# A change to a kernel

A Trainium2 kernel in raw Bass. Each change is traced through the code before it is run; then its result is given, and at the end why.

## The inputs

From the reference program:

~~~python
D_MODEL = 1024
BATCH = 1
SEQ = 256
DEPTH = 1
DEC_BATCH = 1
DEC_SEQ = 2048
PAST_LEN = 512
GRID_W = 64
H_RET = 4
HD_RET = 128
W_RET = H_RET * HD_RET
H_ML = 4
HD_ML = 128
W_ML = H_ML * HD_ML
MIX_W = W_RET + W_ML
N_DIR = 2
IN_COLS = 4 * W_RET + 4 * W_ML + 2 * N_DIR * H_ML
D_FF = 4 * D_MODEL
CHUNK = 128
CONV_W = 3
EPS = 1e-6
ROPE_BASE = 10000.0
F32 = jnp.float32
kernel_name = 'bidir_retention_mlstm_hybrid_dit_step'
_drawn_inputs = setup_inputs
def setup_inputs(seed: int = 0) -> dict:
    key = jax.random.key(seed)
    ks = jax.random.split(key, 26)
    def nrm(k, shape, s):
        return jax.random.normal(k, shape, F32) * s
    hidx = jnp.arange(H_RET, dtype=F32)
    gam = 1.0 - 2.0 ** (-5.0 - hidx)
    base_logit = jnp.log(gam) - jnp.log1p(-gam)
    f_bias = jnp.linspace(3.0, 6.0, H_ML, dtype=F32)
    i_b = nrm(ks[16], (DEPTH, N_DIR, 1, H_ML), 0.1)
    f_b = f_bias + nrm(ks[17], (DEPTH, N_DIR, 1, H_ML), 0.1)
    return {
        'x_prompt': nrm(ks[0], (BATCH, SEQ, D_MODEL), 1.0),
        'x_sample': nrm(ks[1], (DEC_BATCH, DEC_SEQ, D_MODEL), 1.0),
        'state_ret': nrm(ks[2], (DEC_BATCH, DEPTH, N_DIR, H_RET, HD_RET, HD_RET), 0.5),
        'state_mlstm_C': nrm(ks[3], (DEC_BATCH, DEPTH, N_DIR, H_ML, HD_ML, HD_ML), 0.5),
        'state_mlstm_n': nrm(ks[4], (DEC_BATCH, DEPTH, N_DIR, H_ML, HD_ML), 0.5),
        'state_mlstm_m': nrm(ks[5], (DEC_BATCH, DEPTH, N_DIR, H_ML), 0.5),
        'c': nrm(ks[6], (DEC_BATCH, D_MODEL), 1.0),
        'c_ctx': nrm(ks[7], (D_MODEL,), 1.0),
        'w_ada': nrm(ks[8], (DEPTH, D_MODEL, 6 * D_MODEL), 0.5 * D_MODEL ** -0.5),
        'b_ada': nrm(ks[9], (DEPTH, 6 * D_MODEL), 0.1),
        'norm1_g': 1.0 + nrm(ks[10], (DEPTH, D_MODEL), 0.05),
        'norm2_g': 1.0 + nrm(ks[11], (DEPTH, D_MODEL), 0.05),
        'w_in': nrm(ks[12], (DEPTH, D_MODEL, IN_COLS), D_MODEL ** -0.5),
        'conv_w': nrm(ks[13], (DEPTH, CONV_W, 2 * W_ML), CONV_W ** -0.5),
        'ret_decay_logit': base_logit + nrm(ks[14], (DEPTH, N_DIR, H_RET), 0.1),
        'mlstm_gate_bias': jnp.concatenate([i_b, f_b], axis=2),
        'ret_gn_g': 1.0 + nrm(ks[18], (DEPTH, W_RET), 0.05),
        'mlstm_gn_g': 1.0 + nrm(ks[19], (DEPTH, W_ML), 0.05),
        'w_out': nrm(ks[20], (DEPTH, MIX_W, D_MODEL), MIX_W ** -0.5),
        'w_ff1': nrm(ks[21], (DEPTH, D_MODEL, D_FF), D_MODEL ** -0.5),
        'w_ff2': nrm(ks[22], (DEPTH, D_FF, D_MODEL), D_FF ** -0.5),
        'final_g': 1.0 + nrm(ks[23], (D_MODEL,), 0.05),
    }
def setup_inputs(seed=0):
    import zlib
    import numpy as np
    out = dict(_drawn_inputs(seed))
    spreads = {}
    factors = {'state_ret': 4.597,
     'state_mlstm_C': 4.732,
     'state_mlstm_n': 8.0,
     'state_mlstm_m': 8.0,
     'ret_gn_g': 8.0,
     'mlstm_gn_g': 8.0,
     'norm2_g': 4.447}
    for name, (base, spread) in spreads.items():
        noise = np.random.default_rng([zlib.crc32(name.encode()), seed]).standard_normal(out[name].shape)
        drawn = base * np.exp(spread * noise) if base else spread * noise
        out[name] = __import__('jax').numpy.asarray(drawn.astype(out[name].dtype))
    for name, factor in factors.items():
        out[name] = (out[name] * factor).astype(out[name].dtype)
    return out
~~~

## The kernel

This version passes the check below. Parts that the changes do not touch are left out, as marked.

~~~python
from contextlib import ExitStack
import concourse.bass as bass
from concourse import mybir
# ... lines 4 to 9 stand in the diff
KT = D // P
HEADS = 4
HD = 128
W = HEADS * HD
AUG = HD + 1
CTX = 256
LAT = 2048
CTX_TILES = CTX // P
TILES = (CTX + LAT) // P
PAIRS = TILES // 2
TOKENS = CTX + LAT
FF = 4 * D
FF_CHUNKS = FF // P
BLK = 512
MOD = 6 * D
EPS = 1e-6
# ... lines 26 to 28 left out
ROWS = 8
FAR = 1e30
def over_tiles(engine, body):
    for j in range(2):
        body(0, j, 0)
    with engine.Fori(1, PAIRS) as pair:
        for j in range(2):
            body(pair, j, 1)
def build(nc, a, out):
    with ExitStack() as ctx:
        def dram(name, shape):
            return nc.dram_tensor(name, shape, F32).ap()
        s = {
            "mod": dram("mod_rows", [2, MOD]),
            "qkv": dram("qkv_rows", [TOKENS, 4 * W]),
            "mqk": dram("mqk_rows", [TOKENS + 4, 2 * W]),
            "mqk2": dram("conv_rows", [TOKENS, 2 * W]),
            "gate": dram("gate_rows_out", [TOKENS, D]),
            "rows": dram("scalar_rows", [5 * ROWS, TOKENS]),
            "mdec": dram("backward_decays", [TILES, HEADS]),
# ... lines 49 to 55 stand in the diff
            def sb(name, shape):
                return c2.enter_context(nc.sbuf_tensor(name, shape, F32))
            keep = {
                "ident": ident,
                "grows": sb("grows", [P, TOKENS]),
                "mret": sb("mret", [P, HEADS, P]),
                "qdec": sb("qdec", [P, 2, HEADS, P]),
# ... lines 63 to 67 left out
            gate_rows(nc, a, s, keep, out)
            backward_scan(nc, a, s, keep, out)
            forward_scan(nc, a, s, keep, out)
        keep = {"ident": ident}
        output(nc, a, s, keep)
        mlp(nc, a, s, keep, out)
class Scope:
# ... lines 75 to 82 stand in the diff
        self.sems.append(self.nc.alloc_semaphore(name=f"{self.name}_{name}"))
        return self.sems[-1]
# ... lines 85 to 90 stand in the diff
    with ExitStack() as ctx:
        m = Scope(nc, ctx, "mod")
        cond = m.sb("cond", [P, 2, KT])
        sig = m.sb("sig", [P, 2, KT])
        act_c = m.sb("act", [P, 2, KT])
        w = m.sb("w", [P, RING, KT, BLK])
        bias = m.sb("bias", [2, RING, BLK])
        row = m.sb("row", [2, 2, BLK])
        acc = m.ps("acc", [P, 2, BLK])
        cond_loaded, sig_done, silu_done = m.sem("cond_loaded"), m.sem("sig_done"), m.sem("silu_done")
        w_loaded = [m.sem(f"w_loaded{j}") for j in range(RING)]
        product, row_ready = m.sem("product"), m.sem("row_ready")
        row_stored = [m.sem(f"row_stored{j}") for j in range(2)]
        ident_loaded = m.sem("ident_loaded")
        w_ada = a["w_ada"][0].rearrange("(p k) n -> p k n", k=KT)
        block = ctx.enter_context(nc.Block())
# ... lines 107 to 113 left out
        def _(sp):
            sp.dma_start(cond[:, 0, :], a["c_ctx"].rearrange("(p k) -> p k", k=KT)).then_inc(cond_loaded, 16)
            sp.dma_start(cond[:, 1, :], a["c"][0].rearrange("(p k) -> p k", k=KT)).then_inc(cond_loaded, 16)
            sp.dma_start(keep["ident"][:, :], a["ident"]).then_inc(ident_loaded, 16)
            def load(r, j):
                n = r * RING + j
                if not (isinstance(r, int) and r == 0):
                    sp.wait_ge(row_ready, n - RING + 1)
                sp.dma_start(w[:, j, :, :], w_ada[:, :, bass.ts(n, BLK)]).then_inc(w_loaded[j], 16)
                sp.dma_start(bias[:, j, :], a["b_ada"][0:1, bass.ts(n, BLK)].to_broadcast([2, BLK])
                             ).then_inc(w_loaded[j], 16)
            over_blocks(sp, load)
            sp.wait_ge(ident_loaded, 16)
        @block.scalar
        def _(act):
            act.wait_ge(cond_loaded, 32)
            act.activation(sig[:, :, :], cond[:, :, :], ACT.Sigmoid).then_inc(sig_done, 1)
        @block.tensor
        def _(pe):
            pe.wait_ge(silu_done, 1)
            def multiply(r, j):
                n = r * RING + j
                pe.wait_ge(w_loaded[j], 32 * (r + 1))
                if not (isinstance(r, int) and n < 2):
                    pe.wait_ge(row_ready, n - 1)
                for k in range(KT):
                    last = pe.matmul(acc[0:2, j % 2, :], act_c[:, :, k], w[:, j, k, :], start=(k == 0), stop=(k == KT - 1))
                last.then_inc(product, 1)
            over_blocks(pe, multiply)
        @block.vector
        def _(dve):
            dve.wait_ge(sig_done, 1)
            dve.tensor_tensor(act_c[:, :, :], cond[:, :, :], sig[:, :, :], ALU.mult).then_inc(silu_done, 1)
            def add_bias(r, j):
                n = r * RING + j
                dve.wait_ge(product, n + 1)
                if not (isinstance(r, int) and n < 2):
                    dve.wait_ge(row_stored[j % 2], 16 * (2 * r + j // 2))
                dve.tensor_tensor(row[:, j % 2, :], acc[0:2, j % 2, :], bias[:, j, :], ALU.add).then_inc(row_ready, 1)
            over_blocks(dve, add_bias)
        @block.gpsimd
        def _(pool):
            def store(r, j):
                n = r * RING + j
                pool.wait_ge(row_ready, n + 1)
                pool.dma_start(s["mod"][:, bass.ts(n, BLK)], row[:, j % 2, :]).then_inc(row_stored[j % 2], 16)
            over_blocks(pool, store)
            for j in range(2):
                pool.wait_ge(row_stored[j], 16 * NB // 2)
# ... lines 163 to 167 left out
def projection(nc, a, s, keep):
    NB = 8
    ident = keep["ident"]
    with ExitStack() as ctx:
# ... lines 172 to 177 left out
        hT = m.sb("hT", [P, 2, KT, P])
# ... lines 179 to 183 left out
        scale = m.sb("scale", [P, D])
        rope = m.sb("rope", [P, 2, 2, HD // 2])
        turn = m.sb("turn", [P, 2, HEADS, HD // 2])
        junk = m.sb("junk", [P, D])
        ssq = m.sb("ssq", [P, 2])
        mean = m.sb("mean", [P, 2])
        rstd = m.sb("rstd", [P, 2])
        power = m.sb("power", [P, 1])
        zrow = m.sb("zrow", [4, 2 * W])
        acc = m.ps("acc", [P, 4, BLK])
        tps = m.ps("tps", [P, KT, P])
        gps = m.ps("gps", [P, BLK])
        w_loaded = [m.sem(f"w_loaded{n}") for n in range(NB)]
        wg_loaded, gb_loaded = m.sem("wg_loaded"), m.sem("gb_loaded")
        gb_zero, wg_zero, wg_ready = m.sem("gb_zero"), m.sem("wg_zero"), m.sem("wg_ready")
        mod_loaded, gnorm_loaded = m.sem("mod_loaded"), m.sem("gnorm_loaded")
        scale_ready = m.sem("scale_ready")
        x_loaded = [m.sem(f"x_loaded{j}") for j in range(2)]
        ssq_ready, mean_ready, rstd_ready = m.sem("ssq_ready"), m.sem("mean_ready"), m.sem("rstd_ready")
        scaled, h_ready = m.sem("scaled"), m.sem("h_ready")
        transposed, hT_ready = m.sem("transposed"), m.sem("hT_ready")
        product, gate_product = m.sem("product"), m.sem("gate_product")
# ... lines 206 to 212 left out
        power_ready = m.sem("power_ready")
        block = ctx.enter_context(nc.Block())
# ... lines 215 to 218 left out
            def load(pair, j, seq):
                t = 2 * pair + j
                if seq == 1:
                    sp.wait_ge(transposed, t - 1)
                src = a["x_sample"][0, bass.ts(t - CTX_TILES, P), :] if seq else a["x_prompt"][0, bass.ts(t, P), :]
                sp.dma_start(x[:, j, :], src).then_inc(x_loaded[j], 16)
                if seq:
                    sp.wait_ge(staged[1], t - 1)
                    sp.dma_start(rope[:, j, :, :], a["rope"][bass.ts(t - CTX_TILES, P), :, :]).then_inc(x_loaded[j], 16)
# ... lines 228 to 423 left out
def gate_rows(nc, a, s, keep, out):
    G = 64
# ... lines 426 to 435 left out
        final = m.sb("final", [G, 4, TILES, P])
# ... lines 437 to 449 left out
        block = ctx.enter_context(nc.Block())
# ... lines 451 to 459 left out
        def _(sp):
            sp.dma_start(logit[:, :], a["ret_decay_logit"].rearrange("o d h -> o (d h)").to_broadcast([P, 8])
                         ).then_inc(loaded, 16)
            sp.dma_start(shapes[:, :, :], a["shapes"]).then_inc(loaded, 16)
            sp.dma_start(cols[:, :], a["cols"]).then_inc(loaded, 16)
            sp.wait_ge(m_zero, 1)
            for d in range(2):
                sp.dma_start(m_in[32 * d:32 * d + 4, CTX_TILES:CTX_TILES + 1],
                             a["state_mlstm_m"][0, 0, d, :].rearrange("(h o) -> h o", o=1)).then_inc(m_loaded, 16)
# ... lines 469 to 562 left out
        def _(pool):
            pool.memset(m_in[:, :], 0.0).then_inc(m_zero, 1)
            pool.wait_ge(dve_step, DV_FINAL + 3 + 5)
            for kind, src in ((U, ping), (EN, pong), (WE, cum_b), (MX, logi), (WI, logf)):
                for d in range(2):
                    at = kind * ROWS + 4 * d
                    pool.dma_start(s["rows"][at:at + 4, :], src[32 * d:32 * d + 4, :, :].rearrange("p c t -> p (c t)")
                                   ).then_inc(stored, 16)
            for d in range(2):
                pool.dma_start(out["m"][0, 0, d, :].rearrange("(h o) -> h o", o=1), m_ctx[32 * d:32 * d + 4, :]
                               ).then_inc(stored, 16)
            pool.dma_start(s["mdec"].rearrange("c (h o) -> h c o", o=1), logf[32:36, :, 0:1], allow_slow_non_contiguous=True
                           ).then_inc(stored, 16)
            pool.wait_ge(stored, 13 * 16)
# ... lines 577 to 594 left out
        at = slice(W + h * AUG, W + (h + 1) * AUG)
        last = dve.scalar_tensor_tensor(out=new[:, at], in0=old[:, at], scalar=mdec(h),
                                        in1=kv_ml(h), op0=ALU.mult, op1=ALU.add)
# ... lines 598 to 626 left out
        block = ctx.enter_context(nc.Block())
# ... lines 628 to 660 left out
        def _(act):
            def silu(pair, j, seq):
                r = 2 * pair + j
                act.wait_ge(conv_sum, r + 1)
                if seq:
                    act.wait_ge(q_ready, r - 1)
                act.activation(sig[:, j, :], xs[:, j, 1, :], ACT.Sigmoid).then_inc(sig_ready, 1)
            over_tiles(act, silu)
# ... lines 669 to 754 left out
def forward_scan(nc, a, s, keep, out):
    ident = keep["ident"]
    with ExitStack() as ctx:
# ... lines 758 to 780 left out
        mean = m.sb("mean", [P, 8])
        var = m.sb("var", [P, 8])
        rstd = m.sb("rstd", [P, 8])
        power = m.sb("power", [P, 8])
# ... lines 785 to 802 left out
        squared, normed, y_ready = m.sem("squared"), m.sem("normed"), m.sem("y_ready")
        y_stored = [m.sem(f"y_stored{j}") for j in range(2)]
        zeroed, cached, ctx_stored = m.sem("zeroed"), m.sem("cached"), m.sem("ctx_stored")
        power_ready = m.sem("power_ready")
        block = ctx.enter_context(nc.Block())
# ... lines 808 to 867 left out
        def _(pe):
            def chunk_step(pair, j, seq):
# ... lines 870 to 896 left out
                for d in range(2):
                    for h in range(HEADS):
                        at = slice(W + h * AUG, W + (h + 1) * AUG)
                        pe.matmul(num(d, h), aml[:, d, h, :], v1[:, j, h, :], start=True, stop=False)
                        last = pe.matmul(num(d, h), mlq(d, h), (state if d == 0 else bst)[:, j, at],
# ... lines 902 to 905 left out
                for h in range(HEADS):
                    at = slice(h * HD, (h + 1) * HD)
                    pe.matmul(sc[:, 0, at], kret[:, at], qkv[:, j, 2, at], start=True, stop=True)
                for h in range(HEADS):
                    last = pe.matmul(kvm(h), kml[:, h * HD:(h + 1) * HD], v1[:, j, h, :], start=True, stop=True)
# ... lines 911 to 913 left out
        def _(dve):
# ... lines 915 to 917 left out
            def chunk_step(pair, j, seq):
# ... lines 919 to 924 left out
                for d in range(2):
                    for h in range(HEADS):
                        last = dve.scalar_tensor_tensor(out=wts[:, d, h, :], in0=wide[:, j, 0, 4 * d + h, :],
# ... lines 928 to 941 left out
                for d in range(2):
                    last = dve.tensor_tensor(aml[:, d, :, :], sc[:, 1, :].rearrange("p (h t) -> p h t", h=HEADS),
# ... lines 944 to 957 left out
                for d, dst in ((0, o[:, HEADS:2 * HEADS, :]), (1, hb[:, :, :])):
                    last = dve.tensor_tensor(dst.rearrange("p (b g) e -> p b g e", g=2), head_sum(d),
                                             den2[:, 4 * d:4 * d + 4].rearrange("p (b g o) -> p b g o", g=2, o=1)
                                             .to_broadcast([P, 2, 2, HD]), ALU.mult)
                last.then_inc(h_part, 1)
                dve.wait_ge(h_part, c + 1)
                dve.tensor_tensor(o[:, HEADS:2 * HEADS, :], o[:, HEADS:2 * HEADS, :], hb[:, :, :], ALU.add).then_inc(o_ready, 1)
# ... lines 965 to 972 left out
                dve.tensor_reduce(mean[:, :], o[:, :, :], AX_X, ALU.add).then_inc(norm_step, 1)
                dve.wait_ge(norm_step, 5 * c + 1)
                dve.tensor_scalar(mean[:, :], mean[:, :], 1.0 / HD, None, ALU.mult).then_inc(norm_step, 1)
                dve.wait_ge(norm_step, 5 * c + 2)
                wide_mean = mean[:, :].rearrange("p (h o) -> p h o", o=1).to_broadcast([P, 2 * HEADS, HD])
                dve.tensor_tensor(o[:, :, :], o[:, :, :], wide_mean, ALU.subtract).then_inc(centred, 1)
                dve.wait_ge(squared, c + 1)
                dve.wait_ge(centred, c + 1)
                dve.tensor_reduce(var[:, :], y[:, j, :].rearrange("p (h e) -> p h e", e=HD), AX_X, ALU.add).then_inc(norm_step, 1)
                dve.wait_ge(norm_step, 5 * c + 3)
                dve.tensor_scalar(var[:, :], var[:, :], 1.0 / HD, EPS, ALU.mult, ALU.add).then_inc(norm_step, 1)
                dve.wait_ge(norm_step, 5 * c + 5)
                wide_std = rstd[:, :].rearrange("p (h o) -> p h o", o=1).to_broadcast([P, 2 * HEADS, HD])
                dve.tensor_tensor(y[:, j, :].rearrange("p (h e) -> p h e", e=HD), o[:, :, :], wide_std, ALU.mult).then_inc(normed, 1)
                dve.wait_ge(normed, c + 1)
                dve.tensor_tensor(y[:, j, :], y[:, j, :], gate[:, j, :], ALU.mult).then_inc(y_ready, 1)
            over_tiles(dve, chunk_step)
        @block.gpsimd
        def _(pool):
            for j in range(2):
                last = pool.memset(v1[:, j, :, HD:AUG], 1.0)
            last.then_inc(ones_ready, 1)
            pool.memset(power[:, :], -0.5).then_inc(power_ready, 1)
            pool.wait_ge(power_ready, 1)
            def chunk_step(pair, j, seq):
# ... lines 998 to 1000 left out
                pool.tensor_tensor(kret[:, :].rearrange("p (h e) -> p h e", h=HEADS),
                                   qkv[:, j, 1, :].rearrange("p (h e) -> p h e", h=HEADS),
                                   keep["kdec"][:, 0:4].rearrange("p (h o) -> p h o", o=1).to_broadcast([P, HEADS, HD]),
                                   ALU.mult).then_inc(kret_ready, 1)
                pool.wait_ge(cols_ready, c + 1)
                pool.tensor_tensor(kml[:, :].rearrange("p (h e) -> p h e", h=HEADS),
                                   qk[:, j, W:2 * W].rearrange("p (h e) -> p h e", h=HEADS),
                                   cols[:, WE, 0:4].rearrange("p (h o) -> p h o", o=1).to_broadcast([P, HEADS, HD]),
                                   ALU.mult).then_inc(kml_ready, 1)
                pool.wait_ge(norm_step, 5 * c + 4)
                pool.tensor_tensor(rstd[:, :], var[:, :], power[:, :], ALU.pow).then_inc(norm_step, 1)
                pool.wait_ge(y_ready, c + 1)
                pool.dma_start(s["y"][bass.ts(c, P), :], y[:, j, :]).then_inc(y_stored[j], 16)
            over_tiles(pool, chunk_step)
            for j in range(2):
                pool.wait_ge(y_stored[j], 16 * PAIRS)
def output(nc, a, s, keep):
# ... lines 1018 to 1030 stand in the diff
        gain = m.sb("gain", [P, D])
        junk = m.sb("junk", [P, D])
        ssq = m.sb("ssq", [P, 2])
        rstd = m.sb("rstd", [P, 2])
        mean = m.sb("mean", [P, 2])
        power = m.sb("power", [P, 1])
# ... lines 1037 to 1045 stand in the diff
        x1_stored = [m.sem(f"x1_stored{j}") for j in range(2)]
        hT_stored = [m.sem(f"hT_stored{j}") for j in range(2)]
        power_ready = m.sem("power_ready")
        block = ctx.enter_context(nc.Block())
        @block.sync
        def _(sp):
            def load(pair, j, seq):
                t = 2 * pair + j
                if seq:
                    sp.wait_ge(x1_ready, t - 1)
                sp.dma_start(y[:, j, :], s["y"][bass.ts(t, P), :]).then_inc(loaded[j], 16)
                src = a["x_sample"][0, bass.ts(t - CTX_TILES, P), :] if seq else a["x_prompt"][0, bass.ts(t, P), :]
                sp.dma_start(x[:, j, :], src).then_inc(loaded[j], 16)
            for j in range(2):
# ... lines 1060 to 1066 stand in the diff
                                 ).then_inc(mod_loaded, 16)
            sp.dma_start(gain[:, :], a["norm2_g"].to_broadcast([P, D])).then_inc(mod_loaded, 16)
            with sp.Fori(1, PAIRS) as pair:
                for j in range(2):
                    load(pair, j, 1)
        @block.scalar
        def _(act):
            def tile_step(pair, j, seq):
# ... lines 1075 to 1117 stand in the diff
                                         op0=ALU.add, op1=ALU.mult).then_inc(scale_ready, 1)
# ... lines 1119 to 1125 stand in the diff
                dve.tensor_tensor(x1[:, j, :], acc[:, j, :, :].rearrange("p n c -> p (n c)"), g1[:, seq, :], ALU.mult
                                  ).then_inc(gated, 1)
                dve.wait_ge(gated, t + 1)
                dve.wait_ge(loaded[j], 32 * (pair + 1))
                dve.tensor_tensor(x1[:, j, :], x1[:, j, :], x[:, j, :], ALU.add).then_inc(x1_ready, 1)
                dve.wait_ge(ssq_ready, t + 1)
                dve.tensor_scalar(mean[:, j:j + 1], ssq[:, j:j + 1], 1.0 / D, EPS, ALU.mult, ALU.add).then_inc(rstd_step, 1)
                dve.wait_ge(rstd_step, 2 * t + 2)
                if seq:
                    dve.wait_ge(h_T, t - 1)
                dve.scalar_tensor_tensor(out=h[:, j, :], in0=x1[:, j, :], scalar=rstd[:, j:j + 1], in1=scale[:, seq, :],
# ... lines 1137 to 1142 stand in the diff
            pool.memset(power[:, :], -0.5).then_inc(power_ready, 1)
            pool.wait_ge(power_ready, 1)
            def store(pair, j, seq):
                t = 2 * pair + j
                pool.wait_ge(x1_ready, t + 1)
# ... lines 1148 to 1325 stand in the diff
        "b_ada", "norm1_g", "norm2_g", "w_in", "conv_w", "ret_decay_logit", "mlstm_gate_bias", "ret_gn_g", "mlstm_gn_g",
        "w_out", "w_ff1", "w_ff2", "final_g"]
_OUTS = [("y_p", (1, 256, 1024)), ("y_s", (1, 2048, 1024)), ("ret", (1, 1, 2, 4, 128, 128)), ("C", (1, 1, 2, 4, 128, 128)),
         ("n", (1, 1, 2, 4, 128)), ("m", (1, 1, 2, 4))]
def shape_constants():
    import numpy as np
    i = np.arange(128, dtype=np.float32)
# ... lines 1333 to 1337 left out
    rows = np.arange(2048, dtype=np.float32) // 64
    grid_cols = np.arange(2048, dtype=np.float32) % 64
# ... lines 1340 to 1359 left out
~~~

## The check

Each version is built for the chip and then run in the instruction-level simulator with its race detector on. The run must end, and the outputs must be finite and agree with the reference within bounds. A version can fail by a data race, a semaphore race, a deadlock, NaN or inf, wrong values, a read of memory that it has not written, or a refusal by the build. The simulator fills memory that was never written with NaN and refuses most reads of bytes that still belong to an earlier tile.

## Change 1, to the kernel above

~~~diff
--- before.py
+++ after.py
@@ -4,6 +4,7 @@
 ALU = mybir.AluOpType
 ACT = mybir.ActivationFunctionType
 F32 = mybir.dt.float32
+F32R = mybir.dt.float32r
 AX_X = mybir.AxisListType.X
 P = 128
 D = 1024
@@ -49,7 +50,7 @@
             "bst": dram("backward_states", [TILES, P, STATE]),
             "y": dram("mixed_rows", [TOKENS, D]),
             "x1": dram("residual_rows", [TOKENS, D]),
-            "h2T": dram("mlp_in", [P, KT, TOKENS]),
+            "h2T": dram("mlp_in", [P, 2, KT, TOKENS]),
         }
         ident = ctx.enter_context(nc.sbuf_tensor("ident", [P, P], F32))
         with ExitStack() as c2:
@@ -75,8 +76,8 @@
     def __init__(self, nc, ctx, name):
         self.nc, self.ctx, self.name, self.sems = nc, ctx, name, []
         ctx.callback(self.close)
-    def sb(self, name, shape):
-        return self.ctx.enter_context(self.nc.sbuf_tensor(f"{self.name}_{name}", shape, F32))
+    def sb(self, name, shape, dtype=F32):
+        return self.ctx.enter_context(self.nc.sbuf_tensor(f"{self.name}_{name}", shape, dtype))
     def ps(self, name, shape):
         return self.ctx.enter_context(self.nc.psum_tensor(f"{self.name}_{name}", shape, F32))
     def sem(self, name):
@@ -85,6 +86,12 @@
     def close(self):
         self.nc.clear_and_free_semaphores(self.sems)
         self.nc.all_engine_barrier()
+def product(pe, acc, n, left, right):
+    for k in range(n):
+        pe.matmul(acc, left(1, k), right(0, k), start=(k == 0), stop=False)
+        pe.matmul(acc, left(0, k), right(1, k), start=False, stop=False)
+        last = pe.matmul(acc, left(0, k), right(0, k), start=False, stop=(k == n - 1))
+    return last
 def modulation(nc, a, s, keep):
     NB = MOD // BLK
     RING = 4
@@ -1018,13 +1025,14 @@
     ident = keep["ident"]
     with ExitStack() as ctx:
         m = Scope(nc, ctx, "out")
-        w = m.sb("w", [P, KT, D])
+        w = m.sb("w", [P, 2, KT, D], F32R)
+        raw = m.sb("raw", [P, KT, BLK])
         y = m.sb("y", [P, 2, D])
         x = m.sb("x", [P, 2, D])
-        yT = m.sb("yT", [P, 2, KT, P])
+        yT = m.sb("yT", [P, 2, 2, KT, P], F32R)
         x1 = m.sb("x1", [P, 2, D])
         h = m.sb("h", [P, 2, D])
-        hT = m.sb("hT", [P, 2, KT, P])
+        hT = m.sb("hT", [P, 2, 2, KT, P], F32R)
         g1 = m.sb("g1", [P, 2, D])
         shift = m.sb("shift", [P, 2, D])
         scale = m.sb("scale", [P, 2, D])
@@ -1037,9 +1045,10 @@
         yT_ps = m.ps("yT_ps", [P, KT, P])
         hT_ps = m.ps("hT_ps", [P, KT, P])
         acc = m.ps("acc", [P, 2, 2, BLK])
+        w_hi, w_lo, yT_lo, hT_lo = m.sem("w_hi"), m.sem("w_lo"), m.sem("yT_lo"), m.sem("hT_lo")
         w_loaded, mod_loaded, scale_ready = m.sem("w_loaded"), m.sem("mod_loaded"), m.sem("scale_ready")
         loaded = [m.sem(f"loaded{j}") for j in range(2)]
-        y_T, yT_ready, product = m.sem("y_T"), m.sem("yT_ready"), m.sem("product")
+        y_T, yT_ready, product_done = m.sem("y_T"), m.sem("yT_ready"), m.sem("product_done")
         gated, x1_ready, ssq_ready = m.sem("gated"), m.sem("x1_ready"), m.sem("ssq_ready")
         rstd_step, scaled, h_ready = m.sem("rstd_step"), m.sem("scaled"), m.sem("h_ready")
         h_T, hT_ready = m.sem("h_T"), m.sem("hT_ready")
@@ -1060,7 +1069,8 @@
                 load(0, j, 0)
             w_out = a["w_out"][0].rearrange("(k p) n -> p k n", p=P)
             for n in range(2):
-                sp.dma_start(w[:, :, n * BLK:(n + 1) * BLK], w_out[:, :, n * BLK:(n + 1) * BLK]).then_inc(w_loaded, 16)
+                sp.wait_ge(w_lo, n)
+                sp.dma_start(raw[:, :, :], w_out[:, :, n * BLK:(n + 1) * BLK]).then_inc(w_loaded, 16)
             for seq in range(2):
                 for dst, at in ((g1, 2), (shift, 3), (scale, 4)):
                     sp.dma_start(dst[:, seq, :], s["mod"][seq:seq + 1, at * D:(at + 1) * D].to_broadcast([P, D])
@@ -1075,43 +1085,49 @@
                 t = 2 * pair + j
                 act.wait_ge(y_T, t + 1)
                 if seq:
-                    act.wait_ge(product, t - 1)
-                act.activation(yT[:, j, :, :], yT_ps[:, :, :], ACT.Copy).then_inc(yT_ready, 1)
+                    act.wait_ge(product_done, t - 1)
+                act.activation(yT[:, j, 0, :, :], yT_ps[:, :, :], ACT.Copy).then_inc(yT_ready, 1)
                 act.wait_ge(x1_ready, t + 1)
                 act.wait_ge(ssq_ready, t)
                 if seq:
                     act.wait_ge(rstd_step, 2 * (t - 1))
                 act.activation(junk[:, :], x1[:, j, :], ACT.Square, accum_out=ssq[:, j:j + 1]).then_inc(ssq_ready, 1)
                 act.wait_ge(h_T, t + 1)
-                act.wait_ge(hT_stored[j], 16 * pair)
-                act.activation(hT[:, j, :, :], hT_ps[:, :, :], ACT.Copy).then_inc(hT_ready, 1)
+                act.wait_ge(hT_stored[j], 32 * pair)
+                act.activation(hT[:, j, 0, :, :], hT_ps[:, :, :], ACT.Copy).then_inc(hT_ready, 1)
+            for n in range(2):
+                act.wait_ge(w_loaded, 16 * (n + 1))
+                act.activation(w[:, 0, :, n * BLK:(n + 1) * BLK], raw[:, :, :], ACT.Copy).then_inc(w_hi, 1)
             over_tiles(act, tile_step)
         @block.tensor
         def _(pe):
-            pe.wait_ge(w_loaded, 32)
+            pe.wait_ge(w_lo, 2)
             def tile_step(pair, j, seq):
                 t = 2 * pair + j
                 pe.wait_ge(loaded[j], 32 * (pair + 1))
-                pe.wait_ge(yT_ready, t)
+                pe.wait_ge(yT_lo, t)
                 for k in range(KT):
                     last = pe.transpose(yT_ps[:, k, :], y[:, j, k * P:(k + 1) * P], ident[:, :])
                 last.then_inc(y_T, 1)
-                pe.wait_ge(yT_ready, t + 1)
+                pe.wait_ge(yT_lo, t + 1)
                 if seq:
                     pe.wait_ge(gated, t - 1)
                 for n in range(2):
-                    for k in range(KT):
-                        last = pe.matmul(acc[:, j, n, :], yT[:, j, k, :], w[:, k, n * BLK:(n + 1) * BLK],
-                                         start=(k == 0), stop=(k == KT - 1))
-                last.then_inc(product, 1)
+                    last = product(pe, acc[:, j, n, :], KT, lambda part, k: yT[:, j, part, k, :],
+                                   lambda part, k: w[:, part, k, n * BLK:(n + 1) * BLK])
+                last.then_inc(product_done, 1)
                 pe.wait_ge(h_ready, t + 1)
-                pe.wait_ge(hT_ready, t)
+                pe.wait_ge(hT_lo, t)
                 for k in range(KT):
                     last = pe.transpose(hT_ps[:, k, :], h[:, j, k * P:(k + 1) * P], ident[:, :])
                 last.then_inc(h_T, 1)
             over_tiles(pe, tile_step)
         @block.vector
         def _(dve):
+            for n in range(2):
+                dve.wait_ge(w_hi, n + 1)
+                at = slice(n * BLK, (n + 1) * BLK)
+                dve.tensor_tensor(w[:, 1, :, at], raw[:, :, :], w[:, 0, :, at].bitcast(F32), ALU.subtract).then_inc(w_lo, 1)
             dve.wait_ge(mod_loaded, 7 * 16)
             for seq in range(2):
                 dve.scalar_tensor_tensor(out=scale[:, seq, :], in0=scale[:, seq, :], scalar=1.0, in1=gain[:, :],
@@ -1119,7 +1135,10 @@
             dve.wait_ge(scale_ready, 2)
             def tile_step(pair, j, seq):
                 t = 2 * pair + j
-                dve.wait_ge(product, t + 1)
+                dve.wait_ge(yT_ready, t + 1)
+                dve.tensor_tensor(yT[:, j, 1, :, :], yT_ps[:, :, :], yT[:, j, 0, :, :].bitcast(F32), ALU.subtract
+                                  ).then_inc(yT_lo, 1)
+                dve.wait_ge(product_done, t + 1)
                 dve.wait_ge(x1_stored[j], 16 * pair)
                 if seq:
                     dve.wait_ge(h_ready, t - 1)
@@ -1137,6 +1156,9 @@
                                          op0=ALU.mult, op1=ALU.mult).then_inc(scaled, 1)
                 dve.wait_ge(scaled, t + 1)
                 dve.tensor_tensor(h[:, j, :], h[:, j, :], shift[:, seq, :], ALU.add).then_inc(h_ready, 1)
+                dve.wait_ge(hT_ready, t + 1)
+                dve.tensor_tensor(hT[:, j, 1, :, :], hT_ps[:, :, :], hT[:, j, 0, :, :].bitcast(F32), ALU.subtract
+                                  ).then_inc(hT_lo, 1)
             over_tiles(dve, tile_step)
         @block.gpsimd
         def _(pool):
@@ -1148,178 +1170,232 @@
                 pool.dma_start(s["x1"][bass.ts(t, P), :], x1[:, j, :]).then_inc(x1_stored[j], 16)
                 pool.wait_ge(rstd_step, 2 * t + 1)
                 pool.tensor_tensor(rstd[:, j:j + 1], mean[:, j:j + 1], power[:, 0:1], ALU.pow).then_inc(rstd_step, 1)
-                pool.wait_ge(hT_ready, t + 1)
-                pool.dma_start(s["h2T"][:, :, bass.ts(t, P)], hT[:, j, :, :]).then_inc(hT_stored[j], 16)
+                pool.wait_ge(hT_lo, t + 1)
+                for part in range(2):
+                    pool.dma_start(s["h2T"][:, part, :, bass.ts(t, P)], hT[:, j, part, :, :].bitcast(F32)).then_inc(hT_stored[j], 16)
             over_tiles(pool, store)
             for j in range(2):
                 pool.wait_ge(x1_stored[j], 16 * PAIRS)
-                pool.wait_ge(hT_stored[j], 16 * PAIRS)
+                pool.wait_ge(hT_stored[j], 32 * PAIRS)
 def mlp(nc, a, s, keep, out):
-    BLOCKS = [(at, min(BLK, TOKENS - at)) for at in range(0, TOKENS, BLK)]
-    NBL = len(BLOCKS)
+    HALF = TILES // 2
+    HT = HALF * P
+    BLOCKS = 3
+    SIZE = HT // BLOCKS
+    PB = SIZE // P
+    CHUNK_PAIRS = FF_CHUNKS // 2
     with ExitStack() as ctx:
         m = Scope(nc, ctx, "mlp")
-        hT = m.sb("hT", [P, KT, TOKENS])
-        total = m.sb("total", [P, TILES, D])
-        w1 = m.sb("w1", [P, 2, KT, P])
-        w2 = m.sb("w2", [P, 2, D])
-        fT = m.sb("fT", [P, 2, TOKENS])
-        up = m.ps("up", [P, 2, BLK])
+        hT = m.sb("hT", [P, 2, KT, HT], F32R)
+        total = m.sb("total", [P, HALF, D])
+        raw1 = m.sb("raw1", [P, 2, KT, P])
+        raw2 = m.sb("raw2", [P, 2, D])
+        w1 = m.sb("w1", [P, 2, 2, KT, P], F32R)
+        w2 = m.sb("w2", [P, 2, 2, D], F32R)
+        rel = m.sb("rel", [P, 2, SIZE])
+        sq = m.sb("sq", [P, 2, SIZE])
+        fT = m.sb("fT", [P, 2, 2, HT], F32R)
+        x1 = m.sb("x1", [P, 2, D])
+        g2 = m.sb("g2", [P, D])
+        gain = m.sb("gain", [P, D])
+        ssq = m.sb("ssq", [P, 2])
+        mean = m.sb("mean", [P, 2])
+        rstd = m.sb("rstd", [P, 2])
+        power = m.sb("power", [P, 1])
+        up = m.ps("up", [P, BLOCKS, BLK])
         down = m.ps("down", [P, 4, BLK])
-        hT_loaded = [m.sem(f"hT_loaded{i}") for i in range(NBL)]
+        hT_loaded = [m.sem(f"hT_loaded{i}") for i in range(BLOCKS)]
         w_loaded = [m.sem(f"w_loaded{j}") for j in range(2)]
-        total_zero = m.sem("total_zero")
-        up_done, relu_done, squared = m.sem("up_done"), m.sem("relu_done"), m.sem("squared")
+        w_hi, w_lo = m.sem("w_hi"), m.sem("w_lo")
+        up_done, relu_done, sq_ready, f_hi, f_lo = (m.sem(n) for n in ("up_done", "relu_done", "sq_ready", "f_hi", "f_lo"))
         down_done, added = m.sem("down_done"), m.sem("added")
+        g2_loaded, gain_loaded, power_ready = m.sem("g2_loaded"), m.sem("gain_loaded"), m.sem("power_ready")
+        gated, x2_ready, ssq_ready = m.sem("gated"), m.sem("x2_ready"), m.sem("ssq_ready")
+        mean_ready, rstd_ready, y_ready = m.sem("mean_ready"), m.sem("rstd_ready"), m.sem("y_ready")
+        x1_loaded = [m.sem(f"x1_loaded{j}") for j in range(2)]
+        y_stored = [m.sem(f"y_stored{j}") for j in range(2)]
         w_ff1 = a["w_ff1"][0].rearrange("(k p) f -> p k f", p=P)
         w_ff2 = a["w_ff2"][0]
-        matmuls = ctx.enter_context(ExitStack())
-        block = matmuls.enter_context(nc.Block())
-        def bank(j, i):
-            return (NBL * j + i) % 2
-        def over_chunks(engine, body):
+        block = ctx.enter_context(nc.Block())
+        def down_bank(j, t, n):
+            return (2 * HALF * j + 2 * t + n) % 4
+        def over_chunks(engine, half, body):
+            lead = half * CHUNK_PAIRS
             for j in range(2):
-                body(0, j)
-            with engine.Fori(1, FF_CHUNKS // 2) as pair:
+                body(lead, j, half)
+            with engine.Fori(lead + 1, lead + CHUNK_PAIRS) as pair:
                 for j in range(2):
-                    body(pair, j)
+                    body(pair, j, half)
         @block.sync
         def _(sp):
-            def load(pair, j):
+            def load_w(pair, j, half):
                 f = 2 * pair + j
-                if not isinstance(pair, int):
-                    sp.wait_ge(down_done, 2 * TILES * (f - 1))
-                sp.dma_start(w1[:, j, :, :], w_ff1[:, :, bass.ts(f, P)]).then_inc(w_loaded[j], 16)
-                sp.dma_start(w2[:, j, :], w_ff2[bass.ts(f, P), :]).then_inc(w_loaded[j], 16)
-            load(0, 0)
-            for i, (at, size) in enumerate(BLOCKS):
-                sp.dma_start(hT[:, :, at:at + size], s["h2T"][:, :, at:at + size]).then_inc(hT_loaded[i], 16)
-            load(0, 1)
-            with sp.Fori(1, FF_CHUNKS // 2) as pair:
-                for j in range(2):
-                    load(pair, j)
+                at = f - half * FF_CHUNKS
+                if not (isinstance(pair, int) and pair == 0):
+                    sp.wait_ge(w_lo, 2 * (f - 1))
+                sp.dma_start(raw1[:, j, :, :], w_ff1[:, :, bass.ts(at, P)]).then_inc(w_loaded[j], 16)
+                sp.dma_start(raw2[:, j, :], w_ff2[bass.ts(at, P), :]).then_inc(w_loaded[j], 16)
+            def load_x1(t):
+                if t >= 2:
+                    sp.wait_ge(y_stored[t % 2], 16 * (t // 2))
+                sp.dma_start(x1[:, t % 2, :], s["x1"][t * P:(t + 1) * P, :]).then_inc(x1_loaded[t % 2], 16)
+            sp.dma_start(gain[:, :], a["final_g"].rearrange("(o n) -> o n", o=1).to_broadcast([P, D])).then_inc(gain_loaded, 16)
+            for half in range(2):
+                lead = half * CHUNK_PAIRS
+                if half:
+                    sp.wait_ge(up_done, BLOCKS * FF_CHUNKS)
+                for i in range(BLOCKS):
+                    for part in range(2):
+                        sp.dma_start(hT[:, part, :, i * SIZE:(i + 1) * SIZE].bitcast(F32),
+                                     s["h2T"][:, part, :, half * HT + i * SIZE:half * HT + (i + 1) * SIZE]
+                                     ).then_inc(hT_loaded[i], 16)
+                    if i == 0:
+                        load_w(lead, 0, half)
+                load_w(lead, 1, half)
+                for i in range(2):
+                    load_x1(half * HALF + i)
+                with sp.Fori(lead + 1, lead + CHUNK_PAIRS) as pair:
+                    for j in range(2):
+                        load_w(pair, j, half)
+                for t in range(half * HALF, (half + 1) * HALF):
+                    if t == CTX_TILES:
+                        sp.wait_ge(gated, CTX_TILES)
+                    if t in (0, CTX_TILES):
+                        seq = int(t == CTX_TILES)
+                        sp.dma_start(g2[:, :], s["mod"][seq:seq + 1, 5 * D:6 * D].to_broadcast([P, D])).then_inc(g2_loaded, 16)
+                    if t + 2 < (half + 1) * HALF:
+                        load_x1(t + 2)
         @block.scalar
         def _(act):
-            def activate(pair, j):
+            def activate(pair, j, half):
                 f = 2 * pair + j
-                for i, (at, size) in enumerate(BLOCKS):
-                    q = NBL * f + i
+                act.wait_ge(w_loaded[j], 32 * (pair + 1))
+                if not (isinstance(pair, int) and f < 2):
+                    act.wait_ge(up_done, BLOCKS * (f - 1))
+                act.activation(w1[:, j, 0, :, :], raw1[:, j, :, :], ACT.Copy).then_inc(w_hi, 1)
+                if not (isinstance(pair, int) and f < 2):
+                    act.wait_ge(down_done, 2 * HALF * (f - 1))
+                act.activation(w2[:, j, 0, :], raw2[:, j, :], ACT.Copy).then_inc(w_hi, 1)
+                for i in range(BLOCKS):
+                    q = BLOCKS * f + i
+                    b = (BLOCKS * j + i) % 2
+                    ahead = not (isinstance(pair, int) and q < 2)
                     act.wait_ge(up_done, q + 1)
-                    if not isinstance(pair, int) and i == 0:
-                        act.wait_ge(down_done, 2 * TILES * (f - 1))
-                    act.activation(fT[:, j, at:at + size], up[:, bank(j, i), 0:size], ACT.Relu
-                                   ).then_inc(relu_done, 1)
+                    if ahead:
+                        act.wait_ge(f_hi, q - 1)
+                    act.activation(rel[:, b, :], up[:, i, 0:SIZE], ACT.Relu).then_inc(relu_done, 1)
+                    if ahead:
+                        act.wait_ge(f_lo, q - 1)
                     act.wait_ge(relu_done, q + 1)
-                    act.activation(fT[:, j, at:at + size], fT[:, j, at:at + size], ACT.Square).then_inc(squared, 1)
-            over_chunks(act, activate)
+                    act.activation(sq[:, b, :], rel[:, b, :], ACT.Square).then_inc(sq_ready, 1)
+                    if i == 0 and not (isinstance(pair, int) and f < 2):
+                        act.wait_ge(down_done, 2 * HALF * (f - 1))
+                    act.activation(fT[:, j, 0, i * SIZE:(i + 1) * SIZE], rel[:, b, :], ACT.Square).then_inc(f_hi, 1)
+            for half in range(2):
+                over_chunks(act, half, activate)
+                for t in range(half * HALF, (half + 1) * HALF):
+                    act.wait_ge(x2_ready, t + 1)
+                    if t:
+                        act.wait_ge(ssq_ready, t)
+                    if t >= 2:
+                        act.wait_ge(mean_ready, t - 1)
+                    act.activation(total[:, t % HALF, :], x1[:, t % 2, :], ACT.Square, accum_out=ssq[:, t % 2:t % 2 + 1]
+                                   ).then_inc(ssq_ready, 1)
         @block.tensor
         def _(pe):
-            def multiply(pair, j):
+            def multiply(pair, j, half):
                 f = 2 * pair + j
-                pe.wait_ge(w_loaded[j], 32 * (pair + 1))
-                for i, (at, size) in enumerate(BLOCKS):
-                    q = NBL * f + i
+                pe.wait_ge(w_lo, 2 * f + 1)
+                for i in range(BLOCKS):
                     if isinstance(pair, int) and j == 0:
-                        pe.wait_ge(hT_loaded[i], 16)
-                    if not (isinstance(pair, int) and q < 2):
-                        pe.wait_ge(relu_done, q - 1)
-                    for k in range(KT):
-                        last = pe.matmul(up[:, bank(j, i), 0:size], w1[:, j, k, :], hT[:, k, at:at + size],
-                                         start=(k == 0), stop=(k == KT - 1))
+                        pe.wait_ge(hT_loaded[i], 32 * (half + 1))
+                    if not (isinstance(pair, int) and f == 0):
+                        pe.wait_ge(relu_done, BLOCKS * (f - 1) + i + 1)
+                    last = product(pe, up[:, i, 0:SIZE], KT, lambda part, k: w1[:, j, part, k, :],
+                                   lambda part, k: hT[:, part, k, i * SIZE:(i + 1) * SIZE])
                     last.then_inc(up_done, 1)
-                for t in range(TILES):
-                    if t * P % BLK == 0:
-                        pe.wait_ge(squared, NBL * f + t * P // BLK + 1)
+                pe.wait_ge(w_lo, 2 * f + 2)
+                for t in range(HALF):
+                    if t % PB == 0:
+                        pe.wait_ge(f_lo, BLOCKS * f + t // PB + 1)
                     for n in range(2):
-                        q = 2 * TILES * f + 2 * t + n
+                        q = 2 * HALF * f + 2 * t + n
                         if not (isinstance(pair, int) and q < 4):
                             pe.wait_ge(added, q - 3)
-                        pe.matmul(down[:, (2 * t + n) % 4, :], fT[:, j, t * P:(t + 1) * P], w2[:, j, n * BLK:(n + 1) * BLK],
-                                  start=True, stop=True).then_inc(down_done, 1)
-            over_chunks(pe, multiply)
+                        last = product(pe, down[:, down_bank(j, t, n), :], 1, lambda part, k: fT[:, j, part, t * P:(t + 1) * P],
+                                       lambda part, k: w2[:, j, part, n * BLK:(n + 1) * BLK])
+                        last.then_inc(down_done, 1)
+            for half in range(2):
+                over_chunks(pe, half, multiply)
         @block.vector
         def _(dve):
-            dve.wait_ge(total_zero, 1)
-            def add(pair, j):
+            def add(pair, j, half):
                 f = 2 * pair + j
-                for t in range(TILES):
+                first = isinstance(pair, int) and pair == half * CHUNK_PAIRS and j == 0
+                for i in range(BLOCKS):
+                    q = BLOCKS * f + i
+                    b = (BLOCKS * j + i) % 2
+                    dve.wait_ge(f_hi, q + 1)
+                    at = slice(i * SIZE, (i + 1) * SIZE)
+                    dve.tensor_tensor(fT[:, j, 1, at], sq[:, b, :], fT[:, j, 0, at].bitcast(F32), ALU.subtract).then_inc(f_lo, 1)
+                for t in range(HALF):
                     for n in range(2):
-                        q = 2 * TILES * f + 2 * t + n
+                        q = 2 * HALF * f + 2 * t + n
                         dst = total[:, t, n * BLK:(n + 1) * BLK]
                         dve.wait_ge(down_done, q + 1)
-                        if not (isinstance(pair, int) and f == 0):
-                            dve.wait_ge(added, q - 2 * TILES + 1)
-                        dve.tensor_tensor(dst, dst, down[:, (2 * t + n) % 4, :], ALU.add).then_inc(added, 1)
-            over_chunks(dve, add)
+                        if first:
+                            dve.tensor_copy(dst, down[:, down_bank(j, t, n), :]).then_inc(added, 1)
+                        else:
+                            dve.wait_ge(added, q - 2 * HALF + 1)
+                            dve.tensor_tensor(dst, dst, down[:, down_bank(j, t, n), :], ALU.add).then_inc(added, 1)
+            def finish(t):
+                j = t % 2
+                f = total[:, t % HALF, :]
+                if t in (0, CTX_TILES):
+                    dve.wait_ge(g2_loaded, 16 * (1 + int(t == CTX_TILES)))
+                dve.tensor_tensor(f, f, g2[:, :], ALU.mult).then_inc(gated, 1)
+                dve.wait_ge(gated, t + 1)
+                dve.wait_ge(x1_loaded[j], 16 * (t // 2 + 1))
+                dve.tensor_tensor(x1[:, j, :], x1[:, j, :], f, ALU.add).then_inc(x2_ready, 1)
+            def scale(t):
+                j = t % 2
+                dve.wait_ge(ssq_ready, t + 1)
+                dve.tensor_scalar(mean[:, j:j + 1], ssq[:, j:j + 1], 1.0 / D, EPS, ALU.mult, ALU.add).then_inc(mean_ready, 1)
+                dve.wait_ge(rstd_ready, t + 1)
+                dve.wait_ge(x2_ready, t + 1)
+                dve.scalar_tensor_tensor(out=x1[:, j, :], in0=x1[:, j, :], scalar=rstd[:, j:j + 1], in1=gain[:, :],
+                                         op0=ALU.mult, op1=ALU.mult).then_inc(y_ready, 1)
+            dve.wait_ge(gain_loaded, 16)
+            for half in range(2):
+                over_chunks(dve, half, add)
+                dve.wait_ge(added, 2 * HALF * FF_CHUNKS * (half + 1))
+                first, end = half * HALF, (half + 1) * HALF
+                finish(first)
+                for t in range(first, end):
+                    if t + 1 < end:
+                        finish(t + 1)
+                    scale(t)
         @block.gpsimd
         def _(pool):
-            pool.memset(total[:, :, :], 0.0).then_inc(total_zero, 1)
-        matmuls.close()
-        final = ctx.enter_context(nc.Block())
-        flat = hT[:, :, :].rearrange("p k t -> p (k t)")
-        x1 = flat[:, 0:2 * D].rearrange("p (j n) -> p j n", j=2)
-        g2 = flat[:, 2 * D:4 * D].rearrange("p (j n) -> p j n", j=2)
-        gain = flat[:, 4 * D:5 * D]
-        junk = flat[:, 5 * D:6 * D]
-        ssq = flat[:, 6 * D:6 * D + 2]
-        rstd = flat[:, 6 * D + 2:6 * D + 4]
-        mean = flat[:, 6 * D + 4:6 * D + 6]
-        power = flat[:, 6 * D + 6:6 * D + 7]
-        power_ready = m.sem("power_ready")
-        mod_loaded, gated, x2_ready, ssq_ready = m.sem("mod_loaded"), m.sem("gated"), m.sem("x2_ready"), m.sem("ssq_ready")
-        rstd_step, y_ready = m.sem("rstd_step"), m.sem("y_ready")
-        x1_loaded = [m.sem(f"x1_loaded{j}") for j in range(2)]
-        y_stored = [m.sem(f"y_stored{j}") for j in range(2)]
-        @final.sync
-        def _(sp):
-            for seq in range(2):
-                sp.dma_start(g2[:, seq, :], s["mod"][seq:seq + 1, 5 * D:6 * D].to_broadcast([P, D])).then_inc(mod_loaded, 16)
-            sp.dma_start(gain, a["final_g"].rearrange("(o n) -> o n", o=1).to_broadcast([P, D])).then_inc(mod_loaded, 16)
-            def load(pair, j, seq):
-                t = 2 * pair + j
-                if seq:
-                    sp.wait_ge(y_stored[j], 16 * pair)
-                sp.dma_start(x1[:, j, :], s["x1"][bass.ts(t, P), :]).then_inc(x1_loaded[j], 16)
-            over_tiles(sp, load)
-        @final.scalar
-        def _(act):
-            def square(pair, j, seq):
-                t = 2 * pair + j
-                act.wait_ge(x2_ready, t + 1)
-                act.wait_ge(ssq_ready, t)
-                if seq:
-                    act.wait_ge(rstd_step, 2 * (t - 1))
-                act.activation(junk, x1[:, j, :], ACT.Square, accum_out=ssq[:, j:j + 1]).then_inc(ssq_ready, 1)
-            over_tiles(act, square)
-        @final.vector
-        def _(dve):
-            dve.wait_ge(mod_loaded, 48)
-            def tile_step(pair, j, seq):
-                t = 2 * pair + j
-                f = total[:, bass.ds(t, 1), :].rearrange("p o n -> p (o n)")
-                dve.tensor_tensor(f, f, g2[:, seq, :], ALU.mult).then_inc(gated, 1)
-                dve.wait_ge(gated, t + 1)
-                dve.wait_ge(x1_loaded[j], 16 * (pair + 1))
-                dve.tensor_tensor(x1[:, j, :], x1[:, j, :], f, ALU.add).then_inc(x2_ready, 1)
-                dve.wait_ge(ssq_ready, t + 1)
-                dve.tensor_scalar(mean[:, j:j + 1], ssq[:, j:j + 1], 1.0 / D, EPS, ALU.mult, ALU.add).then_inc(rstd_step, 1)
-                dve.wait_ge(rstd_step, 2 * t + 2)
-                dve.wait_ge(x2_ready, t + 1)
-                dve.scalar_tensor_tensor(out=x1[:, j, :], in0=x1[:, j, :], scalar=rstd[:, j:j + 1], in1=gain,
-                                         op0=ALU.mult, op1=ALU.mult).then_inc(y_ready, 1)
-            over_tiles(dve, tile_step)
-        @final.gpsimd
-        def _(pool):
+            def split_w(pair, j, half):
+                f = 2 * pair + j
+                for i, (raw, parts) in enumerate(((raw1[:, j, :, :].rearrange("p k n -> p (k n)"),
+                                                   w1[:, j, :, :, :].rearrange("p c k n -> p c (k n)")),
+                                                  (raw2[:, j, :], w2[:, j, :, :]))):
+                    pool.wait_ge(w_hi, 2 * f + i + 1)
+                    pool.tensor_tensor(parts[:, 1, :], raw, parts[:, 0, :].bitcast(F32), ALU.subtract).then_inc(w_lo, 1)
             pool.memset(power[:, :], -0.5).then_inc(power_ready, 1)
             pool.wait_ge(power_ready, 1)
-            def store(pair, j, seq):
-                t = 2 * pair + j
-                pool.wait_ge(rstd_step, 2 * t + 1)
-                pool.tensor_tensor(rstd[:, j:j + 1], mean[:, j:j + 1], power[:, 0:1], ALU.pow).then_inc(rstd_step, 1)
-                pool.wait_ge(y_ready, t + 1)
-                dst = out["y_s"][0, bass.ts(t - CTX_TILES, P), :] if seq else out["y_p"][0, bass.ts(t, P), :]
-                pool.dma_start(dst, x1[:, j, :]).then_inc(y_stored[j], 16)
-            over_tiles(pool, store)
+            for half in range(2):
+                over_chunks(pool, half, split_w)
+                for t in range(half * HALF, (half + 1) * HALF):
+                    j = t % 2
+                    pool.wait_ge(mean_ready, t + 1)
+                    pool.tensor_tensor(rstd[:, j:j + 1], mean[:, j:j + 1], power[:, 0:1], ALU.pow).then_inc(rstd_ready, 1)
+                    pool.wait_ge(y_ready, t + 1)
+                    dst = out["y_p"][0, t * P:(t + 1) * P, :] if t < CTX_TILES else \
+                        out["y_s"][0, (t - CTX_TILES) * P:(t - CTX_TILES + 1) * P, :]
+                    pool.dma_start(dst, x1[:, j, :]).then_inc(y_stored[j], 16)
             for j in range(2):
                 pool.wait_ge(y_stored[j], 16 * PAIRS)
 _INS = ["x_prompt", "x_sample", "state_ret", "state_mlstm_C", "state_mlstm_n", "state_mlstm_m", "c", "c_ctx", "w_ada",
~~~

### Trace

**Step 1: the hunks.**
- New `F32R`, a dtype argument on `Scope.sb`, and `h2T` becomes `[P, 2, KT, TOKENS]`.
- New module function `product`: three float32r matmuls per k into one accumulation group.
- `output`: `w`, `yT`, `hT` gain a hi/lo part in F32R; new `raw`; new semaphores `w_hi`, `w_lo`, `yT_lo`, `hT_lo`; `product` renamed `product_done`; `hT_stored` counts 32 per tile.
- `mlp` is rewritten: two halves of 9 tiles, 3 blocks of 384 columns, split weights and activations, PSUM `up` 3 banks and `down` 4. The second Block is gone, and its final norm now follows each half on the same queues.
- The zero memset of `total` is removed; `tensor_copy` starts each sum instead.

**Step 2: names.** Does the function `product` collide with semaphores? `modulation` and `projection` bind a local `product` and call no function of that name. `output` now binds `product_done`, and `mlp` binds neither, so both reach the module function. The lambdas run inside the call, so late binding of `n`, `t`, `i` does no harm.

**Step 3: space.** The `mlp` bytes per partition are hT 73728, total 36864, raw1 and raw2 16384, w1 and w2 32768, rel and sq 6144, fT 18432, x1 8192, g2 and gain 8192, small and ident about 540. The sum is about 201244, against about 208 KiB usable (the Trainium skill, SBUF). `output` comes to roughly 181 KB. PSUM is 7 banks in `mlp` and 8 in `output`. All fit.

**Step 4: operand legality.** PE reads F32R for both operands and writes fp32 PSUM. The splitting subtracts take one PSUM input at most: `yT_ps` or `hT_ps` against SBUF. Pool's `split_w` touches SBUF only. The DMAs on `hT` use `.bitcast(F32)` on the SBUF side, so source and destination dtypes agree and no cast is asked of HWDGE (the Trainium skill, DMA: a float32r destination always casts, and casts are SWDGE only). Whether the builder wants a rounding producer for bytes loaded this way, the Trainium skill does not say. This remains a modest risk.

**Step 5: `output` weights.** SP loads raw half 0, then waits `w_lo` 1. ACT waits `w_loaded` 16 and copies, `w_hi` 1; DVE waits `w_hi` 1 and subtracts, `w_lo` 1; SP then overwrites `raw`. Both readers have finished, since `w_lo` follows `w_hi`. PE waits `w_lo` 2. Neither ACT nor DVE has an earlier wait in front, so this proceeds.

**Step 6: `output` tiles.** At t=2, j=0: PE waits `yT_lo` 2 before rewriting `yT_ps`, which covers the ACT and DVE reads of tile 1. ACT waits `product_done` 1, so product 0 has released `yT[:, 0]`. DVE waits `yT_ready` 3, writes the low part, then waits `product_done` 3; PE needed only `yT_lo` 3 for that product. At the tail DVE waits `hT_ready` 3, and ACT had to see `h_T` 3 and `hT_stored[0]` 32, both from work already released. Pool waits `hT_lo` 3 and issues two DMAs, 32 in all. The final wait of 32 × 9 = 288 matches. No cycle appears here.

**Step 7: `mlp` rings.** `q = 3f + i` with f = 2·pair + j has the parity of `(3j + i) % 2`. At q=5, `f_hi` 4 and `f_lo` 4 both say item 3, the last user of slot 1, is done. `up[:, i]` is rewritten after `relu_done` 3(f−1)+i+1, its reader in the previous chunk. For `down`, q = 18f + 2t + n; 36·pair is 0 mod 4, so `down_bank` equals q mod 4, and `added` q−3 covers q−4. `fT[:, j]` is rewritten after `down_done` 18(f−1), all of chunk f−2. `w1` waits `up_done` 3(f−1), and `w2` waits the same down count. SP reloads raw after `w_lo` 2(f−1). At half 1, f=32: SP waits `up_done` 96 before overwriting `hT`, and PE waits `hT_loaded` 64. The counts agree.

**Step 8: does the chunk loop advance?** ACT at chunk f, i=2 needs `f_lo` 3f+1. DVE gives it after the adds of chunk f−1, whose down matmuls PE issues before up(f). PE up(f) needs only `w_lo` 2f+1, from ACT's first copy. Nothing waits backwards.

**Step 9: the tail of half 0, SP side.** Before the tail, x1 tiles 0 and 1 have been loaded. SP then runs `for t in range(half * HALF, ...)`:
- t=0: loads g2 for seq 0 (`g2_loaded` 16), then `load_x1(2)`, which waits `y_stored[0]` 16.
- t=1: no g2; `load_x1(3)` runs `sp.wait_ge(y_stored[t % 2], 16 * (t // 2))`, that is `y_stored[1]` ≥ 16.
- t=2: waits `gated` 2, then loads g2 for seq 1 (`g2_loaded` 32).

**Step 10: the tail of half 0, DVE side.** The sequence is `finish(0)`; at t=0 `finish(1)`, `scale(0)`; at t=1 `finish(2)`, `scale(1)`. `finish(0)` needs `g2_loaded` 16, which is met. `scale(0)` leads to Pool storing tile 0, so `y_stored[0]` becomes 16 and SP passes its t=0 step, loading x1 tile 2. Next comes `finish(2)`: t equals `CTX_TILES` (256/128 = 2), so it runs `dve.wait_ge(g2_loaded, 16 * (1 + 1))`, a wait for 32.

**Step 11: who can supply 32?** Only SP's t=2 iteration. SP stands in t=1 on `y_stored[1]` ≥ 16. The sole increment of `y_stored[1]` at this point is Pool's store of tile 1, after `pool.wait_ge(y_ready, 2)`. The second `y_ready` comes from `scale(1)`, behind `finish(2)` on DVE's queue. Could another increment release it? `g2_loaded` has just these two DMAs, and `y_stored[1]` only odd-tile stores. The cycle is SP → Pool → DVE → SP, with fixed program order on each queue, so timing cannot break it.

**Step 12: the remaining places.** In half 1 there is no g2 switch, so the lookahead of one tile against two x1 slots advances: `finish(t+1)` needs only the store of t−1. ACT's use of `total` as square output follows `x2_ready`, and DVE's `ssq_ready` wait orders it before the next half's copies.

**Step 13: weighing.** The rings and counts of the matmul phases hold. The g2 switch at tile 2 forms a circular wait on every schedule, before any half 1 work completes. The competing risk is a builder rule on float32r inputs loaded through a bitcast, which no printed line shows. The forecast is a deadlock: DVE in `finish(2)`, SP in `load_x1(3)`, Pool on `y_ready` 2.

Verdict before the run: it deadlocks (chance of passing: 3 in 100).

### Result

The version deadlocked.

~~~text
DeadlockException: Deadlock detected!
simulate(): machine quiescent with 7 timeline(s) still parked — deadlock:
  Core 0: PL waits for DVE, DVE waits for SP, SP waits for PL.
  The program has branches, so an instruction said to be still to come may never run.
  Core 0: PL is stuck at I-6865 (TensorTensor, kernel.py:1394): mlp_mean_ready (Sem120) is 1 and must be >= 2. DVE I-6279 (TensorScalarPtr, kernel.py:1363) would add 1, but comes 3 instructions after I-6274, where DVE is stuck; 16 more instructions would add to it.
  Core 0: DVE is stuck at I-6274 (TensorTensor, kernel.py:1356): mlp_g2_loaded (Sem114) is 16 and must be >= 32. SP I-3957 (DMACopy, kernel.py:1265) would add 16, but comes 1 instruction after I-3955, where SP is stuck.
  Core 0: SP is stuck at I-3955 (DMACopy, kernel.py:1241): mlp_y_stored1 (Sem126) is 0 and must be >= 16. PL I-6867 (DMACopy, kernel.py:1398) would add 16, but comes 1 instruction after I-6865, where PL is stuck; 8 more instructions would add to it.
  Core 0: ACT is stuck at I-4190 (EventSemaphore, just before kernel.py:1302): mlp_x2_ready (Sem118) is 2 and must be >= 3. DVE I-6277 (TensorTensor, kernel.py:1359) would add 1, but comes 2 instructions after I-6274, where DVE is stuck; 15 more instructions would add to it.
  Core 0: PE is stuck at I-5132 (EventSemaphore, just before kernel.py:91): mlp_w_lo (Sem106) is 64 and must be >= 65. PL I-6897 (TensorTensor, kernel.py:1386) would add 1, but comes 16 instructions after I-6865, where PL is stuck; 7 more instructions would add to it.
~~~

## Trying a fix

Steps 9 to 11 found this fault. SP's stuck wait, `mlp_y_stored1` 0 of 16, is `load_x1(3)`; DVE's, `mlp_g2_loaded` 16 of 32, is `finish(2)`; PL's, `mlp_mean_ready` 1 of 2, stands before `scale(1)`. The second g2 load must precede `load_x1(3)` on SP.

~~~diff
--- before.py
+++ after.py
@@ -1259,8 +1259,8 @@
                         load_w(pair, j, half)
                 for t in range(half * HALF, (half + 1) * HALF):
-                    if t == CTX_TILES:
+                    if t == CTX_TILES - 1:
                         sp.wait_ge(gated, CTX_TILES)
-                    if t in (0, CTX_TILES):
-                        seq = int(t == CTX_TILES)
+                    if t in (0, CTX_TILES - 1):
+                        seq = int(t == CTX_TILES - 1)
                         sp.dma_start(g2[:, :], s["mod"][seq:seq + 1, 5 * D:6 * D].to_broadcast([P, D])).then_inc(g2_loaded, 16)
                     if t + 2 < (half + 1) * HALF:
~~~

At t=1 SP waits for `gated` 2, which `finish(1)` supplies, behind `finish(0)`, once x1 tile 0 and the first g2 row are loaded, both already requested. That wait also protects the old g2 from overwriting. The second load brings `g2_loaded` to 32, so `finish(2)`, `scale(1)` and the store of tile 1 run and free `load_x1(3)`. No count or space changes. The risk left is in half 1, never yet run, and in the final values; its counts of 64, 96 and 144 recount correctly. Chance of passing: 88 in 100.

The patched version passed the check.

The run confirms that the tail of half 0 and all of half 1 finish with values in bounds; the patched version was not run on a chip. The patch cures the cycle, keeps the single `g2` and the lookahead, and adds no wait. "must precede `load_x1(3)`" is too strong: with DVE running `scale(1)` before `finish(2)`, the store of tile 1 would free `load_x1(3)`, and the second g2 load could stay behind it. PL's stuck wait stands ahead of its store of tile 1, and `scale(1)` supplies it.

## Why change 1 failed

Each engine takes its instructions in order, so a load that stands behind a wait in program order cannot be issued while that wait holds. The rule comes from the code and the message, and no timing breaks the cycle. A chip would hang too (not run).

Before the change, the final Block loaded both rows of `g2` ahead of its tile loop, and DVE waited once for `mod_loaded` 48, so no g2 load stood behind a store wait. DVE also finished each tile before it began the next. The change reduced `g2` to one row, reloaded inside the loop, and let DVE run `finish(t + 1)` before `scale(t)`.

The trace in hindsight. Steps 9 to 11 decided it.

Step 13 is false in "Pool on `y_ready` 2". Pool stops earlier, at `pool.wait_ge(mean_ready, t + 1)`, with `mean_ready` 1 of 2. The cycle is the same, because `scale(1)` makes both increments. Step 11 left out that earlier wait.

Step 8 is false in "PE up(f) needs only `w_lo` 2f+1, from ACT's first copy". Pool makes that increment after the copy, and from the second chunk on PE also waits for `relu_done` at `BLOCKS * (f - 1) + i + 1`. That count comes from ACT's previous chunk, so the step's conclusion stands. Step 6 is false in "PE needed only `yT_lo` 3 for that product". PE also waits there for `gated` at `t - 1`, here 1, which DVE gave in tile 0, so no cycle forms in `output`. The total of 201244 bytes in step 3 recounts correctly.

Step 2 speaks for `projection`, whose body is partly left out. The doubt in step 4 about float32r bytes loaded through a bitcast is settled for builder and simulator, since the patched version keeps those DMAs and passed. It settles nothing about a chip.

To carry over. When a loader engine reloads a single buffer partway through a loop, write out both engines' orders at the switch tile. Check that no earlier wait on the loader needs work the consumer does only after the switch.
